# A change to a kernel

A Trainium2 kernel in raw Bass. Each change is traced through the code before it is run; then its result is given, and at the end why.

## The inputs

From the reference program:

~~~python
D_MODEL = 1024
BATCH = 1
SEQ = 1024
DEPTH = 1
DEC_BATCH = 8
DEC_SEQ = 8
PAST_LEN = 2048
PAGE_SIZE = 128
N_META = 16
N_HEADS = 16
HEAD_DIM = 64
N_KV_HEADS = 4
ATT_WIDTH = N_HEADS * HEAD_DIM
KV_WIDTH = N_KV_HEADS * HEAD_DIM
IDX_HEADS = 8
IDX_DIM = 64
TOPK_MAX = 256
Q_BLOCK = 128
GLA_HEADS = 4
GLA_DK = D_MODEL // 2 // GLA_HEADS
GLA_DV = D_MODEL // GLA_HEADS
GLA_KW = GLA_HEADS * GLA_DK
GLA_VW = GLA_HEADS * GLA_DV
GLA_GATE_RANK = 16
GLA_TAU = 16.0
GLA_CHUNK = 64
N_BRANCHES = 2
D_FF = 4 * D_MODEL
LN_EPS = 1e-5
DEEPNORM_ALPHA = (2 * DEPTH) ** 0.25
DEEPNORM_BETA = (8 * DEPTH) ** -0.25
IN_SIZES = (ATT_WIDTH, KV_WIDTH, KV_WIDTH, IDX_HEADS * IDX_DIM, IDX_DIM, IDX_HEADS,
            GLA_KW, GLA_KW, GLA_VW, GLA_VW, GLA_GATE_RANK, N_BRANCHES * D_MODEL)
IN_WIDTH = sum(IN_SIZES)
kernel_name = 'dsa_gla_gated_hybrid_step'
_drawn_inputs = setup_inputs
def setup_inputs(seed: int = 0) -> dict:
    key = jax.random.key(seed)
    ks = jax.random.split(key, 24)
    f32 = jnp.float32
    n_pages = PAST_LEN // PAGE_SIZE
    n_pool = (5 * DEC_BATCH * n_pages) // 4
    nrm = lambda kk, shape, scale=1.0: jax.random.normal(kk, shape, f32) * scale
    page_table = jax.random.permutation(ks[6], n_pool)[: DEC_BATCH * n_pages]
    page_table = page_table.reshape(DEC_BATCH, n_pages).astype(jnp.int32)
    return {
        'x_prompt': nrm(ks[0], (BATCH, SEQ, D_MODEL)),
        'x_sample': nrm(ks[1], (DEC_BATCH, DEC_SEQ, D_MODEL)),
        'cache_k': nrm(ks[2], (DEPTH, n_pool, PAGE_SIZE, N_KV_HEADS, HEAD_DIM)),
        'cache_v': nrm(ks[3], (DEPTH, n_pool, PAGE_SIZE, N_KV_HEADS, HEAD_DIM)),
        'cache_kidx': nrm(ks[4], (DEPTH, n_pool, PAGE_SIZE, IDX_DIM)),
        'state_gla': nrm(ks[5], (DEPTH, DEC_BATCH, GLA_HEADS, GLA_DK, GLA_DV)),
        'page_table': page_table,
        'meta_tokens': nrm(ks[7], (N_META, D_MODEL)),
        'ln_in_g': 1.0 + nrm(ks[8], (D_MODEL,), 0.02),
        'ln_in_b': nrm(ks[9], (D_MODEL,), 0.02),
        'w_in': nrm(ks[10], (DEPTH, D_MODEL, IN_WIDTH), D_MODEL ** -0.5),
        'w_gla_a2': nrm(ks[11], (DEPTH, GLA_GATE_RANK, GLA_KW), GLA_GATE_RANK ** -0.5),
        'b_gla_a': nrm(ks[12], (DEPTH, GLA_KW), 0.1),
        'gla_norm_g': 1.0 + nrm(ks[13], (DEPTH, GLA_DV), 0.02),
        'w_proj_attn': nrm(ks[14], (DEPTH, ATT_WIDTH, D_MODEL), ATT_WIDTH ** -0.5),
        'w_proj_gla': nrm(ks[15], (DEPTH, GLA_VW, D_MODEL), GLA_VW ** -0.5),
        'w_out': nrm(ks[16], (DEPTH, D_MODEL, D_MODEL), DEEPNORM_BETA * D_MODEL ** -0.5),
        'ln1_g': 1.0 + nrm(ks[17], (DEPTH, D_MODEL), 0.02),
        'ln1_b': nrm(ks[18], (DEPTH, D_MODEL), 0.02),
        'w_ff_up': nrm(ks[19], (DEPTH, D_MODEL, D_FF), D_MODEL ** -0.5),
        'w_ff_down': nrm(ks[20], (DEPTH, D_FF, D_MODEL), DEEPNORM_BETA * D_FF ** -0.5),
        'ln2_g': 1.0 + nrm(ks[21], (DEPTH, D_MODEL), 0.02),
        'ln2_b': nrm(ks[22], (DEPTH, D_MODEL), 0.02),
    }
def setup_inputs(seed=0):
    import zlib
    import numpy as np
    out = dict(_drawn_inputs(seed))
    spreads = {}
    factors = {'gla_norm_g': 24.468,
     'ln1_g': 2.737,
     'ln1_b': 2.785,
     'ln2_g': 7.604,
     'ln2_b': 7.785,
     'cache_k': 3.786,
     'cache_v': 2.982,
     'cache_kidx': 3.149}
    for name, (base, spread) in spreads.items():
        noise = np.random.default_rng([zlib.crc32(name.encode()), seed]).standard_normal(out[name].shape)
        drawn = base * np.exp(spread * noise) if base else spread * noise
        out[name] = jnp.asarray(drawn.astype(out[name].dtype))
    for name, factor in factors.items():
        out[name] = (out[name] * factor).astype(out[name].dtype)
    return out
~~~

## The kernel

This version passes the check below. Parts that the changes do not touch are left out, as marked.

~~~python
from contextlib import ExitStack
import numpy as np
import concourse.bass as bass
from concourse import mybir
F32 = mybir.dt.float32
F32R = mybir.dt.float32r
BF16 = mybir.dt.bfloat16
I32 = mybir.dt.int32
ALU = mybir.AluOpType
ACT = mybir.ActivationFunctionType
AX = mybir.AxisListType
P = 128
D = 1024
KC = D // P
# ... lines 15 to 17 left out
T = TP + TS
NT = -(-T // P)
N3 = T // 3
HD, NH, NKV, G = 64, 16, 4, 4
IH = 8
PAST, PAGE, NPG = 2048, 128, 16
NK = PAST + DS
TOPK = 256
GH, DK, DV, CH = 4, 128, 256, 64
# ... lines 27 to 30 left out
ALPHA = 2 ** 0.25
# ... lines 32 to 34 left out
UNIT = 2048
C_Q, C_K, C_V, C_QI, C_KI, C_GQ, C_GK, C_GV, C_OG, C_A1, C_GT = (
    0, 1024, 1280, 1536, 2048, 2120, 2632, 3144, 4168, 5192, 5208)
U_F1, U_Q, U_N, U_GATE, U_PA, U_PG, U_O, U_FF = 0, 4, 12, 21, 29, 33, 37, 41
# ... lines 39 to 64 left out
def halves_before(u):
    return sum((NT - 1 if is_natural(v) else 1) * (not is_filler(v)) for v in range(min(u, U_FF))) + max(u - U_FF, 0)
def evacs_before(u):
    return sum((NT if is_natural(v) else 2) * (not is_filler(v)) for v in range(u))
def rows_of(t):
    return min(P, T - t * P)
# ... lines 71 to 78 left out
def build(nc, x_all, cache_k, cache_v, cache_kidx, state, page_table, ln_p, w_stream, w_a2, b_a,
# ... lines 80 to 82 left out
    with top:
# ... lines 84 to 105 left out
        ps = top.enter_context(nc.psum_tensor("ps", [P, 8, 512], F32))
# ... lines 107 to 110 left out
        w_hi = sb("w_hi", [P, 2, UNIT], F32R)
        w_lo = sb("w_lo", [P, 2, UNIT], F32R)
        xt_hi = sb("xt_hi", [P, KC, T], F32R)
        xt_lo = sb("xt_lo", [P, KC, T], F32R)
# ... lines 115 to 173 left out
        res = sb("res", [P, NT, D])
        lg2, lb2 = sb("lg2", [P, D]), sb("lb2", [P, D])
# ... lines 176 to 178 left out
        w_split = sem("w_split")
        half_done, unit_done = sem("half_done"), sem("unit_done")
        evac = sem("evac")
# ... lines 182 to 228 left out
        ga_set, ga_in, ga_z, ga_step, ga_e, ga_ready = (
            sem(n) for n in ("ga_set", "ga_in", "ga_z", "ga_step", "ga_e", "ga_ready"))
# ... lines 231 to 233 left out
        pa_mm, pa_ev, pa_out = sem("pa_mm"), sem("pa_ev"), sem("pa_out")
# ... lines 235 to 239 left out
        l_tr, l_hi, l_lo = sem("l_tr"), sem("l_hi"), sem("l_lo")
# ... lines 241 to 255 left out
        def _(pool):
# ... lines 257 to 268 left out
            for n, (tile, compare, fill, pattern, mult) in enumerate(selects):
                if n:
                    pool.wait_ge(consts, n)
                pool.affine_select(out=tile, in_=tile, compare_op=compare, fill=fill, base=0,
                                   pattern=pattern, channel_multiplier=mult).then_inc(consts, 1)
            pool.wait_ge(consts, 7)
            def split(s, landed, used):
                pool.wait_ge(raw_in[s], landed)
                if used is not None:
                    pool.wait_ge(unit_done, used)
# ... lines 279 to 281 left out
                pool.tensor_tensor(w_lo[:, s, :], raw[:, s, :], w_hi[:, s, :].bitcast(F32),
                                   ALU.subtract).then_inc(w_split, 1)
            def shift(which, x, b, tiles):
                for t in tiles:
                    r = rows_of(t)
                    pool.wait_ge(n_g, NT * which + t + 1)
                    pool.tensor_tensor(x[:r, t, :], x[:r, t, :], b[:r, :], ALU.add).then_inc(n_h, 1)
# ... lines 289 to 300 left out
            pool.wait_ge(w_split, U_FF + 1)
# ... lines 302 to 307 left out
            pool.wait_ge(w_split, N_UNITS)
            shift(2, res, lb2, range(NT))
        @block.sync
        def _(sp):
            def load_unit(u, s, landed_before=None):
                if landed_before is not None:
                    sp.wait_ge(w_split, landed_before)
                src = w_stream[u, :, :] if isinstance(u, int) else \
                    w_stream[bass.ds(u, 1), :, :].rearrange("u p n -> (u p) n")
                sp.dma_start(raw[:, s, :], src).then_inc(raw_in[s], 16)
# ... lines 318 to 332 left out
            for t in range(NT):
                r = rows_of(t)
# ... lines 335 to 340 left out
            sp.wait_ge(evac, 4)
# ... lines 342 to 357 left out
            def dup_keys(dst, src_rows, done):
                for half in range(2):
                    d = dst[HD * half:HD * half + HD, :]
# ... lines 361 to 398 left out
            sp.wait_ge(evac, evacs_before(U_N + 1))
# ... lines 400 to 418 left out
            for i in range(NT):
                r = rows_of(i)
                for n in range(NKV):
# ... lines 422 to 429 left out
                    while u < U_PA + 3 and fill_unit_start(u - 3) < fills_by(4 * (j - 1)):
                        load_unit(u, u % 2, u - 1)
                        u += 1
            store_half(NH * NT - 1)
            load_units(u, U_PA + 3)
# ... lines 435 to 440 left out
            def load_k(gg):
                if gg >= 3:
                    sp.wait_ge(kt_tr, gg - 2)
# ... lines 444 to 450 stand in the diff
                for n2 in range(2):
                    for g in range(G):
                        head = G * (2 * j + n2) + g
                        sp.dma_start(
                            qblk[HD * n2:HD * n2 + HD, j, :, DS * head:DS * head + DS],
                            qT_d[HD * head:HD * head + HD, TP:T].rearrange("d (b t) -> d b t", t=DS)
# ... lines 457 to 462 stand in the diff
                    sp.wait_ge(att_tr, b)
                    load_att(b + 1)
                if b + 1 < DB:
# ... lines 466 to 477 left out
            def load_gates(dst, first, src2=None, dst2=None, base=0):
                for m in range(KC):
                    if m >= 2:
                        sp.wait_ge(evac, evacs_before(base) + m - 1)
                    sp.dma_start(dst[:, m % 2, :], gate_d[first + P * m:first + P * m + P, :]).then_inc(g_in[m % 2], 16)
# ... lines 483 to 491 left out
            sp.dma_start(a1T[:, :], a1_d).then_inc(ga_set, 16)
            sp.dma_start(wa2[:, :], w_a2).then_inc(ga_set, 16)
            sp.dma_start(ba[:, :], b_a.rearrange("(h p) -> p h", p=P), allow_slow_non_contiguous=True).then_inc(ga_set, 16)
            for h in range(GH):
# ... lines 496 to 500 left out
                cols = gvog_d[:, DV * h:DV * h + DV]
                sp.dma_start(gv[:, 0:8, :], cols[0:SEQ, :].rearrange("(t p) c -> p t c", p=P)).then_inc(ga_in, 16)
                sp.dma_start(gv[0:META, 8, :], cols[SEQ:TP, :]).then_inc(ga_in, 16)
                sp.dma_start(gvs[:, :], cols[TP:T, :]).then_inc(ga_in, 16)
                sp.dma_start(s0[:, :, :], state[:, h, :, :].rearrange("b p v -> p b v")).then_inc(ga_in, 16)
                for n, (i, at0, r) in enumerate([OT[8]] + OT[:8] + [OT[9]]):
# ... lines 507 to 509 left out
                    if n == 0:
                        sp.wait_ge(pa_ev, 6 * (h + 1))
# ... lines 512 to 514 left out
                        load_unit(U_PG + h, (U_PG + h) % 2, U_PG + h - 1)
# ... lines 516 to 535 left out
            sp.wait_ge(mg_lo, KC)
            sp.dma_start(res[:, 0:8, :], h_d[0:SEQ, :].rearrange("(t p) c -> p t c", p=P)).then_inc(res_in, 16)
            sp.dma_start(res[0:80, 8, :], h_d[SEQ:T, :]).then_inc(res_in, 16)
            sp.dma_start(lg2[:, :], ln_p[2:3, :].broadcast_to((P, D))).then_inc(ln2_in, 16)
# ... lines 540 to 542 left out
            sp.dma_start(lg2[:, :], ln_p[4:5, :].broadcast_to((P, D))).then_inc(ln2_in, 16)
            sp.dma_start(lb2[:, :], ln_p[5:6, :].broadcast_to((P, D))).then_inc(ln2_in, 16)
            with sp.Fori(0, (N_UNITS - 45) // 2) as i:
                for s in range(2):
                    load_unit(2 * i + 45 + s, 1 - s, 2 * i + 44 + s)
            for t in range(NT):
                sp.wait_ge(n_h, 2 * NT + t + 1)
                if t < 8:
                    sp.dma_start(y_p[P * t:P * t + P, :], res[:, t, :]).then_inc(misc_out, 16)
                else:
                    sp.dma_start(y_s, res[META:80, t, :]).then_inc(misc_out, 16)
            sp.wait_ge(misc_out, 16 * (6 + 9))
        @block.tensor
        def _(pe):
            def unit_f(s, ready, free):
                pe.wait_ge(w_split, ready)
                for c in range(2):
                    if free[c] is not None:
                        pe.wait_ge(evac, free[c])
                    for n in range(3):
                        out = ps[:, 3 * c + n, 0:N3]
                        cols = slice(N3 * n, N3 * n + N3)
                        for k in range(KC):
                            at0 = (KC * c + k) * P
                            hi, lo = w_hi[:, s, at0:at0 + P], w_lo[:, s, at0:at0 + P]
                            pe.matmul(out, hi, xt_hi[:, k, cols], start=k == 0, stop=False)
                            pe.matmul(out, hi, xt_lo[:, k, cols], start=False, stop=False)
                            last = pe.matmul(out, lo, xt_hi[:, k, cols], start=False, stop=k == KC - 1)
                    last.then_inc(unit_done if c else half_done, 1)
            def unit_n(s, ready, free, wait=None):
                pe.wait_ge(w_split, ready)
                for t in range(NT):
                    pe.wait_ge(evac, free + t)
                    r = rows_of(t)
                    out = ps[:r, t % 3, 0:256]
                    cols = slice(P * t, P * t + r)
# ... lines 579 to 583 left out
                    last.then_inc(unit_done if t == NT - 1 else half_done, 1)
# ... lines 585 to 608 left out
            pe.wait_ge(evac, 8)
# ... lines 610 to 655 left out
            pe.wait_ge(evac, evacs_before(U_N))
            unit_n(0, U_N + 1, evacs_before(U_N) - 2)
            pe.wait_ge(evac, evacs_before(U_N + 1))
            def fill(f):
                u, m, last_one = fill_unit(f)
                s = u % 2
                if m == 0:
                    pe.wait_ge(w_split, u + 1)
# ... lines 664 to 667 left out
                if f < 8 * NT:
                    r = rows_of(m)
                    out, cols = ps[:r, bank, 0:256], slice(P * m, P * m + r)
# ... lines 671 to 675 left out
                else:
                    out, cols = ps[:, bank, 0:N3], slice(N3 * (m % 3), N3 * (m % 3) + N3)
                    for k in range(KC):
                        at0 = (KC * (m // 3) + k) * P
                        hi, lo = w_hi[:, s, at0:at0 + P], w_lo[:, s, at0:at0 + P]
# ... lines 681 to 683 left out
                last.then_inc(unit_done if last_one else fill_mm, 1)
# ... lines 685 to 704 left out
            def tr(hh, j):
# ... lines 706 to 709 left out
                before = batches_before(hh, j % 2) + j // 2
                if before:
                    pe.wait_ge(pt_a if j == 1 else pt_v, before)
# ... lines 713 to 715 left out
            def av(hh, j):
                i, n = hh // NH, hh % NH // G
                r = rows_of(i)
# ... lines 719 to 823 left out
                        ptr(j + 1)
                    av(j)
            o_transposed(DB - 1)
            pe.wait_ge(d_pv, 3 * DB)
# ... lines 828 to 854 stand in the diff
                    i, at0, r = order[n]
                    e = 10 * h + n
                    if e >= 2:
                        pe.wait_ge(ga_am, e - 1)
# ... lines 859 to 861 left out
                    else:
                        for c in range(2):
                            cols = slice(at0 + CH * c, at0 + CH * c + CH)
                            pe.matmul(ps[CH * c:CH * c + CH, e % 2, 0:CH], kd[:, cols], gq[:, cols], start=True, stop=True)
                    pe.transpose(ps[:r, 2 + e % 2, 0:DK], gk[:, at0:at0 + r], ident[:, :]).then_inc(ga_at, 1)
                intra(0)
# ... lines 868 to 873 stand in the diff
                    pe.wait_ge(ga_kn, e + 1)
                    if n == 9:
                        pe.wait_ge(ga_q, h + 1)
# ... lines 877 to 882 left out
                        for half in range(4):
                            pe.wait_ge(ga_s, 26 * h + 17 + 2 * max(half - 1, 0))
                            for m in range(2):
                                b = 2 * half + m
                                last = pe.matmul(ps[:, 4 + half % 2, DV * m:DV * m + DV], kem[:, b, :], gvs[:, :],
# ... lines 888 to 895 stand in the diff
                        pe.wait_ge(ga_s, 26 * h)
                    if n == 0:
                        pe.matmul(ps[:, 4, 0:DV], ken[:r, e % 2, :], gv[:r, 8, :], start=True, stop=True).then_inc(ga_u, 1)
                    else:
                        for c in range(2):
                            rows = slice(CH * c, CH * c + CH)
# ... lines 902 to 908 left out
                    else:
                        for c in range(2):
                            rows = slice(CH * c, CH * c + CH)
# ... lines 912 to 925 left out
            for u in range(U_PG, U_O):
                e0 = evacs_before(u)
                unit_f(u % 2, u + 1, [e0 + c - 1 for c in range(2)])
            pe.wait_ge(evac, evacs_before(U_O))
            barrier(pe, 9)
            pe.wait_ge(mg_lo, KC)
            for u in range(U_O, U_FF):
                unit_n(u % 2, u + 1, evacs_before(u) - 2)
            for t in range(NT):
                if t == 0:
                    pe.wait_ge(evac, evacs_before(U_FF))
                if t >= 4:
                    pe.wait_ge(l_lo, t - 3)
                pe.wait_ge(n_h, NT + t + 1)
                transpose_tile(res[:, t, :], rows_of(t), 2 * (t % 4), l_tr)
            pe.wait_ge(l_lo, NT)
            barrier(pe, 10)
            def up(s, ready, free):
                pe.wait_ge(w_split, ready)
                for c in range(2):
                    if free is not None:
                        pe.wait_ge(f_relu, free + c)
                    for n in range(3):
                        out = ps[:, 3 * c + n, 0:N3]
                        cols = slice(N3 * n, N3 * n + N3)
                        for k in range(KC):
                            at0 = (KC * c + k) * P
                            hi, lo = w_hi[:, s, at0:at0 + P], w_lo[:, s, at0:at0 + P]
                            pe.matmul(out, hi, xt_hi[:, k, cols], start=k == 0, stop=False)
                            pe.matmul(out, hi, xt_lo[:, k, cols], start=False, stop=False)
                            last = pe.matmul(out, lo, xt_hi[:, k, cols], start=False, stop=k == KC - 1)
                    last.then_inc(unit_done if c else half_done, 1)
            def down(s, a, ready, hidden, adds):
                pe.wait_ge(w_split, ready)
                pe.wait_ge(f_lo, hidden)
                for m in range(2 * NT):
                    t, hf = m // 2, m % 2
                    r = rows_of(t)
# ... lines 964 to 968 left out
                    for k in range(2):
                        cols = slice(P * t, P * t + r)
                        w = slice(1024 * k + 512 * hf, 1024 * k + 512 * hf + 512)
                        pe.matmul(out, a_hi[:, a, k, cols], w_hi[:, s, w], start=k == 0, stop=False)
                        pe.matmul(out, a_lo[:, a, k, cols], w_hi[:, s, w], start=False, stop=False)
                        last = pe.matmul(out, a_hi[:, a, k, cols], w_lo[:, s, w], start=False, stop=k == 1)
                    last.then_inc(unit_done if m == 2 * NT - 1 else f_half, 1)
            up(1, U_FF + 1, None)
            up(0, U_FF + 2, 1)
            down(1, 0, U_FF + 3, 2, None)
            with pe.Fori(0, (FB - 2) // 2) as i:
                for o in range(2):
                    up(0, 4 * i + (U_FF + 4 + 2 * o), 4 * i + (2 * o + 3))
                    down(1, 1 - o, 4 * i + (U_FF + 5 + 2 * o), 4 * i + (4 + 2 * o), 36 * i + 18 * (o + 1))
            down(0, 1, N_UNITS, 2 * FB, 18 * (FB - 1))
        @block.scalar
        def _(act):
            def chunk_ready(c, halves, units):
                act.wait_ge(unit_done if c else half_done, units if c else halves)
# ... lines 988 to 996 stand in the diff
                        act.activation(small[:r, 2 + t % 2:3 + t % 2], small[:r, t % 2:t % 2 + 1], ACT.Sqrt).then_inc(n_std, 1)
                    if 1 <= t <= NT:
                        u = t - 1
                        r = rows_of(u)
# ... lines 1001 to 1008 stand in the diff
                        act.activation(xt_hi[:, :, P * u:P * u + r], src[:, :, :r], ACT.Copy).then_inc(ok, 1)
            norm(0, h_sb, tr_ok, hi_ok)
            barrier(act, 1)
            for e in range(8):
                u, c = e // 2, e % 2
                chunk_ready(c, u + 1, u + 1)
                dst = kT3[:, e, :] if e < 4 else stg[:, c, :]
                if e >= 6:
                    act.wait_ge(st_out[c], 16)
                act.activation(dst.rearrange("p (n m) -> p n m", m=N3), ps[:, 3 * c:3 * c + 3, 0:N3], ACT.Copy).then_inc(evac, 1)
                if e >= 4:
                    to_dram(e + 1, qiT_d[P * (e - 4):P * (e - 4) + P, :], dst, st_out[c])
# ... lines 1021 to 1046 left out
            def f_out(i, u0, per, n_before, dst, func):
                for s in range(2):
                    for c in range(2):
                        u = u0 + s
                        e = 4 * i + (evacs_before(u) + c)
                        chunk_ready(c, 2 * i + (halves_before(u) + 1), 2 * i + (u + 1))
                        act.wait_ge(st_out[c], 32 * i + 16 * (n_before + s))
                        act.activation(stg[:, c, :].rearrange("p (n m) -> p n m", m=N3),
                                       ps[:, 3 * c:3 * c + 3, 0:N3], func).then_inc(evac, 1)
                        rows = dst[bass.ds(512 * i + P * (2 * s + c), P), :]
# ... lines 1057 to 1059 left out
            for t in range(NT):
                r = rows_of(t)
                if t == NT - 1:
                    act.wait_ge(unit_done, U_N + 1)
                else:
                    act.wait_ge(half_done, halves_before(U_N) + t + 1)
                act.activation(vnat[:r, t, :], ps[:r, t % 3, 0:256], ACT.Copy).then_inc(evac, 1)
            for c in range(2):
                act.wait_ge(st_out[c], 16 * 10)
            def fill_out(f):
                u, m, last_one = fill_unit(f)
                if last_one:
                    act.wait_ge(unit_done, u + 1)
# ... lines 1073 to 1077 left out
                if f < 8 * NT:
                    r, wid = rows_of(m), 256
                    col = 256 * (u - U_N - 1)
                    dst = gvog_d[P * m:P * m + r, col:col + 256]
                else:
                    r, wid = P, N3
                    row = P * (2 * (u - U_GATE) + m // 3)
                    dst = gate_d[row:row + P, N3 * (m % 3):N3 * (m % 3) + N3]
# ... lines 1086 to 1088 left out
                act.dma_start(dst, fill_at[:r, s, 0:wid]).then_inc(fst_out[s], 16)
# ... lines 1090 to 1099 left out
            def q_split(j):
                r = rows_of(j // NKV)
# ... lines 1102 to 1105 left out
            def exp(hh):
                i = hh // NH
                r = rows_of(i)
                _, w, np_ = keys_of(i)
                act.wait_ge(mx_ok, hh + 1)
                part = pP[:r, hh % 2, 0:w * np_]
                act.activation(part, part, ACT.Exp, bias=mx[:r, hh % 2:hh % 2 + 1], scale=-1.0,
# ... lines 1113 to 1117 left out
            for hh in range(NH * NT):
                i = hh // NH
                r = rows_of(i)
# ... lines 1121 to 1134 left out
            def att_hi(i):
# ... lines 1136 to 1138 left out
                act.activation(xt_hi[:, :, P * i:P * i + r], src[:, :, :r], ACT.Copy).then_inc(hi_ok, 1)
# ... lines 1140 to 1174 left out
            act.activation(xt_hi[:, :, TP:T], attT[:, :, :], ACT.Copy).then_inc(hi_ok, 1)
            barrier(act, 6)
            def sigmoid(dst, m, per, n0):
                act.wait_ge(g_in[m % 2], n0 + per * (m // 2 + 1))
                act.activation(dst[:, m % 2, :], dst[:, m % 2, :], ACT.Sigmoid).then_inc(g_sig, 1)
            for c in range(2):
                sigmoid(gst, c, 16, 0)
            act.wait_ge(ga_set, 48)
            for h in range(GH):
                act.wait_ge(ga_lg, h + 1)
                act.activation(zz[:, :].rearrange("p (n m) -> p n m", m=N3), ps[:, 0:3, 0:N3], ACT.Identity,
# ... lines 1186 to 1220 left out
            for n in range(12):
# ... lines 1222 to 1225 left out
                if n >= 2:
# ... lines 1227 to 1229 left out
                    act.activation(xt_hi[:, :, at0:at0 + r], src[:, :, :r], ACT.Copy).then_inc(po_hi, 1)
            barrier(act, 8)
            for m in range(KC):
                sigmoid(gst2, m, 32, 64)
# ... lines 1234 to 1240 stand in the diff
                    chunk_ready(c, halves, units)
                    if lows is not None:
                        act.wait_ge(f_lo, lows + c)
                    act.activation(rl[:, c, :].rearrange("p (n m) -> p n m", m=N3), ps[:, 3 * c:3 * c + 3, 0:N3],
                                   ACT.Relu).then_inc(f_relu, 1)
                    act.wait_ge(f_sq, squares + c)
                    if used is not None:
                        act.wait_ge(unit_done, used)
                    act.activation(a_hi[:, a, c, :], rl[:, c, :], ACT.Copy).then_inc(f_hi, 1)
            hb = halves_before(U_FF)
            hidden(0, hb + 1, U_FF + 1, None, 1, None)
            hidden(1, hb + 2, U_FF + 2, 1, 3, None)
            with act.Fori(0, (FB - 2) // 2) as i:
                for o in range(2):
                    hidden(o, 2 * i + (hb + 3 + o), 4 * i + (U_FF + 4 + 2 * o), 4 * i + (3 + 2 * o),
                           4 * i + (5 + 2 * o), 4 * i + (U_FF + 3 + 2 * o))
# ... lines 1257 to 1265 stand in the diff
                            before(t)
                        for half in range(2):
                            dve.bn_stats(stats[:r, t % 2, half, :], x[:r, t, 512 * half:512 * half + 512])
                        dve.drain()
                        dve.bn_aggr(mv[:r, t % 2, :], stats[:r, t % 2, :, :])
                        dve.drain()
                        dve.tensor_scalar(small[:r, t % 2:t % 2 + 1], mv[:r, t % 2, 1:2], EPS, None, ALU.add).then_inc(n_var, 1)
                    if 1 <= t <= NT:
                        u = t - 1
                        r = rows_of(u)
                        inv = small[:r, 4 + u % 2:5 + u % 2]
                        dve.wait_ge(n_std, n0 + u + 1)
                        dve.reciprocal(inv, small[:r, 2 + u % 2:3 + u % 2])
                        dve.drain()
                        dve.tensor_scalar(small[:r, 6 + u % 2:7 + u % 2], mv[:r, u % 2, 0:1], inv, -1.0,
                                          ALU.mult, ALU.mult).then_inc(n_shift, 1)
                    if 2 <= t <= NT + 1:
                        u = t - 2
# ... lines 1284 to 1291 stand in the diff
                n = cols.stop - cols.start
                src = flat[:, 1024 * slot:1024 * slot + 1024].rearrange("p (k n) -> p k n", n=P)
                dve.tensor_tensor(xt_lo[:, :, cols], src[:, :, :n], xt_hi[:, :, cols].bitcast(F32),
                                  ALU.subtract).then_inc(ok, 1)
# ... lines 1296 to 1299 left out
            norm(0, h_sb, lg, x_landed, hi_ok, lo_ok)
            dve.memset(ssq[:, :, :], 0.0)
            dve.wait_ge(consts, 7)
            dve.tensor_reduce(delta[:, :], d8[:, :, :].rearrange("p i j -> p j i"), AX.X, ALU.add)
            dve.tensor_reduce(bsel[:, :], d8[:, :, :], AX.X, ALU.add)
# ... lines 1305 to 1307 left out
            dve.tensor_tensor(triS[:, :], delta[:, :], m8[:TS, :], ALU.mult)
            dve.drain()
            dve.tensor_reduce(small[:TS, 8:9], triS[:, :], AX.X, ALU.add)
            dve.drain()
            dve.tensor_scalar(triS[:, :], m8[:TS, :], small[:TS, 8:9], NEG, ALU.is_gt, ALU.mult)
            barrier(dve, 1)
            dve.memset(kiS[:, TP:1056].bitcast(F32), 0.0)
            for t in range(NT):
                r = rows_of(t)
# ... lines 1317 to 1319 left out
                dve.tensor_scalar(winat[:r, t, :], ps[:r, 6 + t % 2, 256 + HD:256 + HD + IH], IH ** -0.5, None, ALU.mult)
                dve.tensor_copy(relu[:r, t % 2, 0:384], ps[:r, 6 + t % 2, 0:384]).then_inc(kn_ok, 1)
            dve.wait_ge(ks_hi, 1)
            lower = slice(HD, P)
            dve.tensor_tensor(kiS[lower, 0:TP], relu[lower, 1, 0:TP], kiS[lower, 0:TP].bitcast(F32),
                              ALU.subtract).then_inc(ks_ok, 1)
            for i in range(1, 8):
# ... lines 1327 to 1331 left out
                for h in range(IH):
                    g = IH * (i - 1) + h
                    dve.wait_ge(ix_relu, g + 1)
                    if h == 0:
                        dve.tensor_scalar(acc, relu[:, g % 2, 0:L], winat[:, i, 0:1], None, ALU.mult).then_inc(ix_acc, 1)
                    else:
                        dve.wait_ge(ix_acc, g)
                        dve.scalar_tensor_tensor(acc, relu[:, g % 2, 0:L], winat[:, i, h:h + 1], acc,
                                                 ALU.mult, ALU.add).then_inc(ix_acc, 1)
                dve.drain()
                dve.tensor_tensor(acc[:, L - P:L], acc[:, L - P:L], tri[:, :], ALU.add)
            barrier(dve, 2)
            dve.wait_ge(sx_in, 16 * 16)
            for b in range(DB):
                dve.tensor_scalar(wb[:, b, :], delta[:, :], wsel[:, b:b + 1], IH ** -0.5, ALU.mult, ALU.mult)
# ... lines 1347 to 1365 left out
            dve.tensor_tensor(iscS[:, PAST:NK], iscS[:, PAST:NK], triS[:, :], ALU.add)
# ... lines 1367 to 1369 left out
            def as_float(dst, src):
                dve.tensor_scalar(low_m[:, :], src[:, :], 31, 0x7FFFFFFF, ALU.arith_shift_right, ALU.bitwise_and)
                dve.drain()
                dve.scalar_tensor_tensor(dst[:, :], low_m[:, :], -1, src[:, :], ALU.bitwise_xor, ALU.bitwise_xor)
# ... lines 1374 to 1379 left out
            with dve.Fori(0, 32):
# ... lines 1381 to 1384 left out
                for j, (x, m, r, n) in enumerate(sets):
                    dve.tensor_scalar(m, x, take[:r, j:j + 1].bitcast(F32), None, ALU.is_ge, ALU.add,
                                      accum_out=cnt[:r, j:j + 1])
                dve.drain()
                dve.tensor_scalar(low_m[:, :], cnt[:, :], float(TOPK), -1.0, ALU.is_ge, ALU.mult)
# ... lines 1390 to 1396 left out
            for j, (x, m, r, n) in enumerate(sets):
                dve.tensor_scalar(m, x, take[:r, j:j + 1].bitcast(F32), None, ALU.is_gt, ALU.add,
                                  accum_out=cnt[:r, j:j + 1])
            dve.drain()
            dve.tensor_scalar(need[:, :], cnt[:, :], -1.0, float(TOPK), ALU.mult, ALU.add)
            dve.drain()
            for j, (x, m, r, n) in enumerate(sets):
# ... lines 1404 to 1406 left out
                dve.tensor_tensor_scan(x, eq, eq, 0.0, ALU.add, ALU.max)
# ... lines 1408 to 1414 left out
                last, add = (m[:, n - P:n], tri[:, :]) if r == P else (m[:, PAST:NK], triS[:, :])
# ... lines 1416 to 1430 left out
            def masked_max(hh):
# ... lines 1432 to 1440 left out
                dve.tensor_tensor_reduce(out=v(pP[:r, hh % 2, 0:w * np_]), in0=ps[:r, bank:bank + np_, 0:w],
                                         in1=v(mask), scale=-HD ** -0.5, scalar=3e38, op0=ALU.add, op1=ALU.min,
                                         accum_out=mx[:r, hh % 2:hh % 2 + 1]).then_inc(mx_ok, 1)
            def evac_p(hh, j):
                i = hh // NH
                r, size = rows_of(i), min(4, (i + 2 if i < 8 else 1) - 4 * j)
# ... lines 1447 to 1454 left out
            def scale(hh):
                i, m = hh // NH, hh % NH
                r = rows_of(i)
# ... lines 1458 to 1464 left out
                dve.tensor_scalar(attn[:r, HD * m:HD * m + HD], ps[:r, 6, 0:HD], inv, None,
                                  ALU.mult).then_inc(o_ev, 1)
# ... lines 1467 to 1483 left out
            for b in range(DB):
                dve.tensor_scalar(esel[:, b, :, :], delta[:, None, :].broadcast_to((TS, NH, DS)), bsel[:, b:b + 1],
                                  None, ALU.mult)
            dve.drain().then_inc(d_set, 1)
            def att_lo(i):
                r = P if i < 8 else META
                cols = slice(P * i, P * i + r)
                dve.wait_ge(hi_ok, NT + i + 1)
                src = flat[:, 2560:3584].rearrange("p (k n) -> p k n", n=P)
                dve.tensor_tensor(xt_lo[:, :, cols], src[:, :, :r], xt_hi[:, :, cols].bitcast(F32),
# ... lines 1494 to 1499 left out
            def o_out(b):
                dve.wait_ge(d_ot, b + 1)
                for half in range(2):
                    rows = slice(HD * half, HD * half + HD)
# ... lines 1504 to 1508 left out
            for b in range(DB):
# ... lines 1510 to 1516 left out
                dve.tensor_scalar(mx[:, 1:2], mx[:, 0:1], -HD ** -0.5, None, ALU.mult).then_inc(d_mx, 1)
# ... lines 1518 to 1523 left out
                dve.tensor_scalar(pS[:, :], pS[:, :], small[:, 9:10], None, ALU.mult).then_inc(d_p, 1)
# ... lines 1525 to 1533 left out
                for n in range(NKV):
                    rows = slice(32 * n, 32 * n + 32)
# ... lines 1536 to 1540 left out
            dve.tensor_tensor(xt_lo[:, :, TP:T], attT[:, :, :], xt_hi[:, :, TP:T].bitcast(F32), ALU.subtract)
            barrier(dve, 6)
            def gated(m, base, g, dst, add=None, sig=0):
                e = evacs_before(base) + m
                u = base + m // 2
                if m % 2:
                    dve.wait_ge(unit_done, u + 1)
                else:
                    dve.wait_ge(half_done, halves_before(u) + 1)
                dve.wait_ge(g_sig, sig + m + 1)
                v = lambda a: a.rearrange("p (n m) -> p n m", m=N3)
                ins = dve.tensor_tensor(v(dst), ps[:, 3 * (m % 2):3 * (m % 2) + 3, 0:N3], v(g[:, m % 2, :]), ALU.mult)
                if add is not None:
                    dve.drain()
                    ins = dve.tensor_tensor(dst, dst, add[:, m % 2, :], ALU.add)
                ins.then_inc(evac, 1)
            def pa_gated(h, q):
# ... lines 1558 to 1564 stand in the diff
            dve.memset(reset[:, 0:SEQ].rearrange("p (c n) -> p c n", n=CH)[:, :, 0:1], 0.0)
            dve.memset(reset[:, SEQ:SEQ + 1], 0.0)
            dve.memset(reset[:, TP:T].rearrange("p (c n) -> p c n", n=DS)[:, :, 0:1], 0.0)
            dve.tensor_tensor(bd64[:, :].rearrange("p (b t) -> p b t", t=DS),
                              causal[:TS, :].rearrange("p (b t) -> p b t", t=DS),
# ... lines 1570 to 1582 stand in the diff
                for (a, z, n), at0 in zip(segs, (0, 16, 17)):
                    k = (z - a) // n
# ... lines 1585 to 1591 stand in the diff
                for a, z, n in segs:
                    v = bb[:, a:z].rearrange("p (c n) -> p c n", n=n)
# ... lines 1594 to 1607 stand in the diff
                for n in range(11):
                    if n < 10:
                        i, at0, r = order[n]
                        e = 10 * h + n
# ... lines 1612 to 1616 left out
                        dve.tensor_tensor(at[:r, e % 2, 0:wid], ps[:r, e % 2, 0:wid], m[:r, 0:wid], ALU.mult).then_inc(ga_am, 1)
# ... lines 1618 to 1624 left out
                    elif nn < 9:
                        dve.wait_ge(ga_u, 13 * h + nn + 1)
                        for c in range(2):
# ... lines 1628 to 1631 left out
                            dve.scalar_tensor_tensor(sx[:, (chunk + 1) % 4, :], sx[:, chunk % 4, :],
                                                     dec[:, chunk:chunk + 1],
                                                     ps[:, 4 + c, 0:DV], ALU.mult, ALU.add).then_inc(ga_s, 1)
                i, at0, r = order[9]
                dve.wait_ge(ga_kn, 10 * h + 10)
                dve.tensor_tensor(kem[:, :, :], ken[:TS, (10 * h + 9) % 2, :][:, None, :].broadcast_to((TS, DB, DK)),
                                  bsel[:, :].unsqueeze(2).broadcast_to((TS, DB, DK)), ALU.mult).then_inc(ga_q, 1)
                dve.wait_ge(ga_o, 10 * h + 10)
                for b in range(DB):
                    if b % 2 == 0:
                        dve.wait_ge(ga_u, 13 * h + 9 + b // 2 + 1)
                    dve.scalar_tensor_tensor(s0[:, b, :], s0[:, b, :], dec[:, 17 + b:18 + b],
                                             ps[:, 4 + (b // 2) % 2, DV * (b % 2):DV * (b % 2) + DV],
                                             ALU.mult, ALU.add).then_inc(ga_s, 1)
# ... lines 1646 to 1650 left out
            dve.tensor_scalar(ssq[:, :, :], ssq[:, :, :], 1.0 / DV, EPS, ALU.mult, ALU.add).then_inc(po_v, 1)
# ... lines 1652 to 1655 left out
            for n in range(12):
                if n < 10:
# ... lines 1658 to 1660 left out
                    for h in range(GH):
                        dve.scalar_tensor_tensor(o[:, h, :], o[:, h, :], ssq[:r, i, h:h + 1], gnb[:r, :], ALU.mult, ALU.mult)
                    dve.wait_ge(po_sl, n + 1)
                    dve.drain()
                    dve.tensor_tensor(oin[:r, n % 4, :], oin[:r, n % 4, :], ogin[:r, n % 4, :], ALU.mult).then_inc(po_ok, 1)
                if n >= 2:
                    i, at0, r = OT[n - 2]
                    dve.wait_ge(po_hi, n - 1)
                    lo_part(slice(at0, at0 + r), (n - 2) % 4, po_lo)
            barrier(dve, 8)
            for m in range(KC):
                gated(m, U_PG, gst2, merged[:, m, :], pst2, KC)
            barrier(dve, 9)
            for c in range(KC):
# ... lines 1675 to 1692 stand in the diff
                dve.tensor_tensor(rl[:, c, :], rl[:, c, :], rl[:, c, :], ALU.mult).then_inc(f_sq, 1)
            def low(c, a, his):
                dve.wait_ge(f_hi, his + c)
                dve.tensor_tensor(a_lo[:, a, c, :], rl[:, c, :], a_hi[:, a, c, :].bitcast(F32), ALU.subtract).then_inc(f_lo, 1)
            def sums(m0, m1, halves, units, first=False):
                for m in range(m0, m1):
                    t, hf = m // 2, m % 2
                    r = rows_of(t)
                    if m == 2 * NT - 1:
                        dve.wait_ge(unit_done, units)
                    else:
                        dve.wait_ge(f_half, halves + m)
                    dst = res[:r, t, 512 * hf:512 * hf + 512]
                    if first:
                        dve.scalar_tensor_tensor(dst, dst, ALPHA, ps[:r, 6 + m % 2, :], ALU.mult, ALU.add).then_inc(f_add, 1)
                    else:
                        dve.tensor_tensor(dst, dst, ps[:r, 6 + m % 2, :], ALU.add).then_inc(f_add, 1)
# ... lines 1710 to 1713 left out
            sums(0, 18, 1, U_FF + 3, True)
            with dve.Fori(0, (FB - 2) // 2) as i:
                for o in range(2):
# ... lines 1717 to 1719 left out
                    hv, uv = 34 * i + 17 * (o + 1) + 1, 4 * i + (U_FF + 5 + 2 * o)
# ... lines 1721 to 1728 left out
            norm(2, res, lg2, last_sums)
def tr_before(hh):
    return sum(batches_of(h // NH) for h in range(hh))
def _units(inp):
    def f_unit(w, c0, c1):
        parts = [w[:, c:c + P].reshape(KC, P, P).transpose(1, 0, 2) for c in (c0, c1)]
        return np.concatenate(parts, axis=1).reshape(P, UNIT)
    def n_unit(w, c0):
        return w[:, c0:c0 + 256].reshape(KC, P, 256).transpose(1, 0, 2).reshape(P, UNIT)
# ... lines 1738 to 1787 left out
~~~

## The check

Each version is built for the chip and then run in the instruction-level simulator with its race detector on. The run must end, and the outputs must be finite and agree with the reference within bounds. A version can fail by a data race, a semaphore race, a deadlock, NaN or inf, wrong values, a read of memory that it has not written, or a refusal by the build. The simulator fills memory that was never written with NaN and refuses most reads of bytes that still belong to an earlier tile.

## Change 1, to the kernel above

~~~diff
--- before.py
+++ after.py
@@ -444,7 +444,6 @@
                 load_pages(sp, kpg[:, gg % 3, :, :], cache_k, gg // 4, gg % 4, kg_in[gg % 3])
             for gg in range(3):
                 load_k(gg)
-            load_unit(U_PA + 3, (U_PA + 3) % 2, U_PA + 2)
             sp.wait_ge(d_set, 1)
             sp.wait_ge(misc_out, 16 * 6)
             for j in range(2):
@@ -457,6 +456,7 @@
                         ).then_inc(d_cst, 16)
             load_att(0)
             load_att(1)
+            load_unit(U_PA + 3, (U_PA + 3) % 2, U_PA + 2)
             for b in range(DB):
                 load_k(4 * b + 3)
                 if b >= 1 and b + 1 < NT:
@@ -828,27 +828,33 @@
             pe.wait_ge(d_pa, 2 * DB)
             att_tile(8)
             barrier(pe, 6)
-            pe.wait_ge(ga_set, 48)
+            def project(h, q):
+                s = (U_PA + h) % 2
+                if q == 0:
+                    pe.wait_ge(w_split, U_PA + h + 1)
+                if 6 * h + q >= 2:
+                    pe.wait_ge(pa_ev, 6 * h + q - 1)
+                out, cols = ps[:, 3 if q % 2 else 7, 0:N3], slice(N3 * (q % 3), N3 * (q % 3) + N3)
+                for k in range(KC):
+                    at0 = (KC * (q // 3) + k) * P
+                    hi, lo = w_hi[:, s, at0:at0 + P], w_lo[:, s, at0:at0 + P]
+                    pe.matmul(out, hi, xt_hi[:, k, cols], start=k == 0, stop=False)
+                    pe.matmul(out, hi, xt_lo[:, k, cols], start=False, stop=False)
+                    last = pe.matmul(out, lo, xt_hi[:, k, cols], start=False, stop=k == KC - 1)
+                last.then_inc(unit_done if q == 5 else pa_mm, 1)
             for h in range(GH):
-                if h:
+                project(h, 0)
+                project(h, 1)
+                if h == 0:
+                    pe.wait_ge(ga_set, 48)
+                else:
                     pe.wait_ge(ga_head, h)
                 for n in range(3):
                     last = pe.matmul(ps[:, n, 0:N3], wa2[:, DK * h:DK * h + DK], a1T[:, N3 * n:N3 * n + N3],
                                      start=True, stop=True)
                 last.then_inc(ga_lg, 1)
-                s = (U_PA + h) % 2
-                pe.wait_ge(w_split, U_PA + h + 1)
-                for q in range(6):
-                    if 6 * h + q >= 2:
-                        pe.wait_ge(pa_ev, 6 * h + q - 1)
-                    out, cols = ps[:, 5 + 2 * (q % 2), 0:N3], slice(N3 * (q % 3), N3 * (q % 3) + N3)
-                    for k in range(KC):
-                        at0 = (KC * (q // 3) + k) * P
-                        hi, lo = w_hi[:, s, at0:at0 + P], w_lo[:, s, at0:at0 + P]
-                        pe.matmul(out, hi, xt_hi[:, k, cols], start=k == 0, stop=False)
-                        pe.matmul(out, hi, xt_lo[:, k, cols], start=False, stop=False)
-                        last = pe.matmul(out, lo, xt_hi[:, k, cols], start=False, stop=k == KC - 1)
-                    last.then_inc(unit_done if q == 5 else pa_mm, 1)
+                for q in range(2, 6):
+                    project(h, q)
                 pe.wait_ge(ga_ready, h + 1)
                 order = [OT[8]] + OT[:8] + [OT[9]]
                 def intra(n):
@@ -868,6 +874,8 @@
                 for n in range(10):
                     i, at0, r = order[n]
                     e = 10 * h + n
+                    if n == 0:
+                        pe.wait_ge(pa_ev, 6 * (h + 1))
                     if n < 9:
                         intra(n + 1)
                     pe.wait_ge(ga_am, e + 1)
@@ -888,8 +896,6 @@
                                                  start=True, stop=True)
                             last.then_inc(ga_u, 1)
                         continue
-                    if n == 1:
-                        pe.wait_ge(pa_ev, 6 * (h + 1))
                     if n:
                         pe.wait_ge(ga_s, 26 * h + 2 * (n - 1) + 1)
                     elif h:
@@ -988,9 +994,9 @@
             def to_dram(e, dst, src, done):
                 act.wait_ge(evac, e)
                 act.dma_start(dst, src).then_inc(done, 16)
-            def norm(which, x, transposed=None, ok=None):
+            def norm(which, x, transposed=None, ok=None, lag=4):
                 n0 = NT * which
-                for t in range(NT + (4 if ok else 1)):
+                for t in range(NT + (lag if ok else 1)):
                     if t < NT:
                         r = rows_of(t)
                         act.wait_ge(n_var, n0 + t + 1)
@@ -1001,8 +1007,8 @@
                         act.wait_ge(n_shift, n0 + u + 1)
                         act.activation(x[:r, u, :], x[:r, u, :], ACT.Identity, bias=small[:r, 6 + u % 2:7 + u % 2],
                                        scale=small[:r, 4 + u % 2:5 + u % 2]).then_inc(n_z, 1)
-                    if ok and t >= 4:
-                        u = t - 4
+                    if ok and t >= lag:
+                        u = t - lag
                         r = rows_of(u)
                         act.wait_ge(transposed, u + 1)
                         src = flat[:, 1024 * (u % 4):1024 * (u % 4) + 1024].rearrange("p (k n) -> p k n", n=P)
@@ -1234,7 +1240,7 @@
             barrier(act, 9)
             for c in range(KC):
                 act.activation(xt_hi[:, c, :], merged[:, c, :], ACT.Copy).then_inc(mg_hi, 1)
-            norm(1, res, l_tr, l_hi)
+            norm(1, res, l_tr, l_hi, NT)
             barrier(act, 10)
             def hidden(a, halves, units, lows, squares, used):
                 for c in range(2):
@@ -1257,9 +1263,9 @@
             norm(2, res)
         @block.vector
         def _(dve):
-            def norm(which, x, g, before=None, hi=None, lo=None):
+            def norm(which, x, g, before=None, hi=None, lo=None, lag=4):
                 n0 = NT * which
-                for t in range(NT + (4 if lo else 2)):
+                for t in range(NT + (lag if lo else 2)):
                     if t < NT:
                         r = rows_of(t)
                         if before:
@@ -1284,8 +1290,8 @@
                         r = rows_of(u)
                         dve.wait_ge(n_z, n0 + u + 1)
                         dve.tensor_tensor(x[:r, u, :], x[:r, u, :], g[:r, :], ALU.mult).then_inc(n_g, 1)
-                    if lo and t >= 4:
-                        u = t - 4
+                    if lo and t >= lag:
+                        u = t - lag
                         dve.wait_ge(hi, u + 1)
                         lo_part(slice(P * u, P * u + rows_of(u)), u % 4, lo)
             def lo_part(cols, slot, ok):
@@ -1558,7 +1564,7 @@
                 dve.wait_ge(unit_done if q == 5 else pa_mm, U_PA + h + 1 if q == 5 else 5 * h + q + 1)
                 dve.wait_ge(g_sig, 2 * h + q // 3 + 1)
                 part = gst[:, q // 3, N3 * (q % 3):N3 * (q % 3) + N3]
-                dve.tensor_tensor(part, ps[:, 5 + 2 * (q % 2), 0:N3], part, ALU.mult).then_inc(pa_ev, 1)
+                dve.tensor_tensor(part, ps[:, 3 if q % 2 else 7, 0:N3], part, ALU.mult).then_inc(pa_ev, 1)
             dve.memset(reset[:, :], 1.0)
             dve.memset(qdm[:, :], 0.0)
             dve.drain()
@@ -1570,13 +1576,15 @@
                               bsel[:, :].unsqueeze(2).broadcast_to((TS, DB, DS)), ALU.mult)
             segs = [(0, SEQ, CH), (SEQ, TP, META), (TP, T, DS)]
             for h in range(GH):
+                pa_gated(h, 0)
                 dve.wait_ge(ga_z, h + 1)
                 dve.scalar_tensor_tensor(kd[:, :], zz[:, :], -1.0, zz[:, :], ALU.mult, ALU.min).then_inc(ga_step, 1)
+                pa_gated(h, 1)
                 dve.wait_ge(ga_e, 4 * h + 1)
                 dve.scalar_tensor_tensor(zz[:, :], zz[:, :], 0.0, kd[:, :], ALU.min, ALU.subtract)
                 dve.drain()
                 dve.tensor_tensor_scan(bb[:, :], reset[:, :], zz[:, :], 0.0, ALU.mult, ALU.add).then_inc(ga_step, 1)
-                pa_gated(h, 0)
+                pa_gated(h, 2)
                 dve.wait_ge(ga_in, 96 * (h + 1))
                 dve.wait_ge(ga_e, 4 * h + 2)
                 dve.scalar_tensor_tensor(gq[:, :], gq[:, :], DK ** -0.5, zz[:, :], ALU.mult, ALU.mult)
@@ -1585,7 +1593,7 @@
                     dve.tensor_copy(dec[:, at0:at0 + k].unsqueeze(2),
                                     zz[:, a:z].rearrange("p (c n) -> p c n", n=n)[:, :, n - 1:n])
                 dve.drain().then_inc(ga_step, 1)
-                pa_gated(h, 1)
+                pa_gated(h, 3)
                 dve.wait_ge(ga_e, 4 * h + 3)
                 dve.tensor_tensor(kd[:, :], gk[:, :], zz[:, :], ALU.mult)
                 dve.drain()
@@ -1594,14 +1602,13 @@
                     dve.tensor_tensor(zz[:, a:z].rearrange("p (c n) -> p c n", n=n),
                                       v[:, :, n - 1:n].broadcast_to((P, (z - a) // n, n)), v, ALU.subtract)
                 dve.drain().then_inc(ga_step, 1)
-                pa_gated(h, 2)
+                pa_gated(h, 4)
                 dve.wait_ge(ga_e, 4 * h + 4)
                 dve.tensor_tensor(gk[:, :], gk[:, :], zz[:, :], ALU.mult)
                 dve.tensor_copy(qdm[:, :].rearrange("p (b c) -> p b c", c=72)[:, :, 0:DS],
                                 gq[:, TP:T].rearrange("p (b t) -> p b t", t=DS))
                 dve.drain().then_inc(ga_ready, 1)
-                for q in range(3, 6):
-                    pa_gated(h, q)
+                pa_gated(h, 5)
                 order = [OT[8]] + OT[:8] + [OT[9]]
                 if h:
                     dve.wait_ge(ga_so, 32 * h)
@@ -1675,18 +1682,22 @@
                 dve.wait_ge(mg_hi, c + 1)
                 dve.tensor_tensor(xt_lo[:, c, :], merged[:, c, :], xt_hi[:, c, :].bitcast(F32), ALU.subtract).then_inc(mg_lo, 1)
             dve.wait_ge(res_in, 32)
-            for u in range(U_O, U_FF):
+            def onto_res(u, t):
+                r = rows_of(t)
+                if t == NT - 1:
+                    dve.wait_ge(unit_done, u + 1)
+                else:
+                    dve.wait_ge(half_done, halves_before(u) + t + 1)
+                dst = res[:r, t, 256 * (u - U_O):256 * (u - U_O) + 256]
+                dve.scalar_tensor_tensor(dst, dst, ALPHA, ps[:r, t % 3, 0:256], ALU.mult, ALU.add).then_inc(evac, 1)
+            for u in range(U_O, U_FF - 1):
                 for t in range(NT):
-                    r = rows_of(t)
-                    if t == NT - 1:
-                        dve.wait_ge(unit_done, u + 1)
-                    else:
-                        dve.wait_ge(half_done, halves_before(u) + t + 1)
-                    dst = res[:r, t, 256 * (u - U_O):256 * (u - U_O) + 256]
-                    dve.scalar_tensor_tensor(dst, dst, ALPHA, ps[:r, t % 3, 0:256], ALU.mult, ALU.add).then_inc(evac, 1)
-            dve.drain()
+                    onto_res(u, t)
+            def last_unit(t):
+                onto_res(U_FF - 1, t)
+                dve.drain()
             dve.wait_ge(ln2_in, 32)
-            norm(1, res, lg2, None, l_hi, l_lo)
+            norm(1, res, lg2, last_unit, l_hi, l_lo, NT)
             barrier(dve, 10)
             def square(c, relus):
                 dve.wait_ge(f_relu, relus + c)
~~~

### Trace

1. The hunks in order.
- SP: `load_unit(U_PA + 3, ...)` moves below `load_att(0)` and `load_att(1)` (raw slot 0, `raw_in[0]`).
- PE: the projection becomes `project(h, q)`. Trips 0 and 1 precede `ga_set`/`ga_head`; banks change from 5/7 to 7 (even q) and 3 (odd q).
- PE: `pa_ev >= 6*(h+1)` moves from n == 1 to n == 0, ahead of `intra(n + 1)`.
- ACT and DVE: `norm` gains `lag`; the second norm uses NT.
- DVE: `pa_gated` reads banks 7/3, and its six calls move earlier.
- DVE: the last U_O unit's evacuation becomes the `before` hook of `norm(1)`.

2. SP load. U_PA+3 = 36 and its slot is 0. `load_unit` waits `w_split >= 35`, so units 0..34 are split. Unit 34, the last user of raw slot 0, has therefore been read before the DMA overwrites it. Does something between the two places need unit 36? The visible reader of that unit is `project(3, 0)`, after barrier 6. The two `load_att` bodies are left out, but they serve attention. The load still precedes the batch loop, and unit 36 is needed only at head 3.

3. Counts. `project` signals `pa_mm` for q 0..4 and `unit_done` at q 5. `pa_gated` waits `pa_mm >= 5*h+q+1`, or `unit_done >= U_PA+h+1`. Head 0 gives pa_mm 1..5; head 3 gives 16..20. These agree. The bank formula `3 if q%2 else 7` is the same on PE and DVE.

4. Reuse inside a head. `project(h, q)` waits `pa_ev >= 6h+q-1`. For h=0, q=2 that is 1, so trip 0 has left bank 7. For q=3 it is 2, so trip 1 has left bank 3. For h=1, q=0 it is 5, so head 0's q=4 has left bank 7. For h=1, q=1 it is 6, so q=5 has left bank 3. Projections never overtake their own readers.

5. Can PE and DVE lock up? PE issues q0, q1 and the logits with no need of the current head's `pa_ev`. DVE takes q0 (`pa_mm` 5h+1), then waits `ga_z`, which ACT derives from `ga_lg`. PE reaches the logits without DVE's help in this head.
PE's q4 needs DVE's q2, placed before `ga_in` and `ga_e` 4h+2. PE's q5 needs DVE's q3, before `ga_e` 4h+3. ACT's exponentials need `ga_step`, signalled by DVE ahead of these points.
DVE's q4 precedes `ga_ready`; PE has issued q4 before waiting on `ga_ready`. DVE's q5 follows `ga_ready` and needs only PE's q5, already issued. PE's n == 0 wait of 6(h+1) is then met. No cycle among these lines.

6. The sigmoids. `pa_gated(h, 0)` now waits `g_sig >= 2h+1` before DVE signals `ga_step` of that head. For head 0, ACT issues both sigmoids before its head loop. For later heads ACT's sigmoids stand in left-out lines; a place after a `ga_step` wait in the new head would lock. The printed lines do not show such a place.

7. Bank 3 against transposes. `intra(n)` transposes into bank `2 + e % 2`. `intra(0)` has even e and uses bank 2; `intra(1)` is the first on bank 3 and now follows the n == 0 wait, so all six projection reads have finished. Bank 7 is not written between that wait and the old place.
At the end of a head, n=9 has its transpose in bank 3. PE waits `ga_kn >= 10h+10`, which signals `ken` made from that transpose, before going on to `project(h+1, 1)`. That hazard closes, and the old bank 5 hazard (DVE's s0 updates reading banks 4 and 5) is gone because bank 5 is no longer projected into.

8. Bank 7 across heads. `project(h+1, 0)` writes bank 7 before `ga_head`. Is there a reader of bank 7 from n=9? Banks 0..5 are taken by scores, transposes and updates, so the o outputs plausibly alternate 6 and 7. Their lines, and their reader, are left out.
The printed chain is: PE's half 2 waits `ga_s >= 26h+19`, half 3 waits 26h+21. DVE makes values past 17 only after `dve.wait_ge(ga_o, 10 * h + 10)`. If `ga_o` is counted by the o evacuation, bank 7 is free on every schedule. If PE counts it and n=9's o output is in bank 7, the read is ordered only by `ga_head`, now too late, and the PSUM collision warning of the Trainium skill's PSUM page would apply.
DVE's following `ga_u` wait would already imply PE's o matmul had finished, since the TensorE page says matmuls complete in program order. A separate `ga_o` wait thus carries information mainly in the first reading. This remains the open point.

9. `norm(1)` with lag 9. ACT runs t = 0..17. At t=9 it normalises tile 8, then takes hi(0). DVE at t=8 evacuates tile 8 of the last unit, bringing `evac` to `evacs_before(U_FF)`; only then may PE transpose. DVE's first lo is at t=9, after the last evacuation, so it does not wait for transposes that wait for it. With lag 4 that cycle would exist; NT breaks it.
At t=9 DVE signals shift(8) before lo(0); at t=10 it needs `n_z` of tile 8, which ACT issues before hi(0). PE t=4 needs `l_lo >= 1`; lo(0) depends only on transpose 0 and hi(0). The tail t=17 handles tile 8 in slot 0.

10. Data in that norm. `last_unit(t)` writes `res[:, t, 768:1024]`, then `dve.drain()`, then `bn_stats` reads tile t. Earlier units wrote other columns earlier on the same queue, before that drain. ACT touches tile t only after `n_shift`, so the removed drain leaves nothing bare. `unit_n` waits `e0-2+t`, met by evacuations 0..t-3; those depend on ACT and DVE norm steps, never on a later PE tile.

11. Operands. DVE reads one PSUM input per `tensor_tensor`; 368 fp32 columns are 1472 bytes, inside one bank. No buffer grows.

12. Weighing. Every visible count and order closes. The riskiest new access is the early write of bank 7 by `project(h+1, 0)`; the likely closer is `dve.wait_ge(ga_o, 10 * h + 10)` followed by the PE wait on `ga_s`. Were `ga_o` a PE count and n=9's o output in bank 7, a PSUM race would be met first. The forecast is a pass, with that race as the main alternative.

Verdict before the run: it passes the check (chance of passing: 64 in 100).

### Result

The version passed the check.

## Why change 1 passed

A near version deadlocked:

~~~text
DeadlockException: Deadlock detected!
simulate(): machine quiescent with 60 timeline(s) still parked — deadlock:
  core 0 I-160: parked on SemWait { wait: SyncWait { sync_type: semaphore, id: 118, ant_name: Some("n_g"), wait_mode: sem_ge_imm, wait_value: Some(13), wait_reg: None }, receive_overhead_ns: 35 }
  core 0 I-17247: parked on SemWait { wait: SyncWait { sync_type: semaphore, id: 105, ant_name: Some("evac"), wait_mode: sem_ge_imm, wait_value: Some(74), wait_reg: None }, receive_overhead_ns: 29 }
[cut]
~~~

From that version to this one:

~~~diff
--- before.py
+++ after.py
@@ -995,7 +995,7 @@
                 act.wait_ge(evac, e)
                 act.dma_start(dst, src).then_inc(done, 16)
-            def norm(which, x, transposed=None, ok=None):
+            def norm(which, x, transposed=None, ok=None, lag=4):
                 n0 = NT * which
-                for t in range(NT + (4 if ok else 1)):
+                for t in range(NT + (lag if ok else 1)):
                     if t < NT:
                         r = rows_of(t)
@@ -1008,6 +1008,6 @@
                         act.activation(x[:r, u, :], x[:r, u, :], ACT.Identity, bias=small[:r, 6 + u % 2:7 + u % 2],
                                        scale=small[:r, 4 + u % 2:5 + u % 2]).then_inc(n_z, 1)
-                    if ok and t >= 4:
-                        u = t - 4
+                    if ok and t >= lag:
+                        u = t - lag
                         r = rows_of(u)
                         act.wait_ge(transposed, u + 1)
@@ -1241,5 +1241,5 @@
             for c in range(KC):
                 act.activation(xt_hi[:, c, :], merged[:, c, :], ACT.Copy).then_inc(mg_hi, 1)
-            norm(1, res, l_tr, l_hi)
+            norm(1, res, l_tr, l_hi, NT)
             barrier(act, 10)
             def hidden(a, halves, units, lows, squares, used):
@@ -1264,7 +1264,7 @@
         @block.vector
         def _(dve):
-            def norm(which, x, g, before=None, hi=None, lo=None):
+            def norm(which, x, g, before=None, hi=None, lo=None, lag=4):
                 n0 = NT * which
-                for t in range(NT + (4 if lo else 2)):
+                for t in range(NT + (lag if lo else 2)):
                     if t < NT:
                         r = rows_of(t)
@@ -1291,6 +1291,6 @@
                         dve.wait_ge(n_z, n0 + u + 1)
                         dve.tensor_tensor(x[:r, u, :], x[:r, u, :], g[:r, :], ALU.mult).then_inc(n_g, 1)
-                    if lo and t >= 4:
-                        u = t - 4
+                    if lo and t >= lag:
+                        u = t - lag
                         dve.wait_ge(hi, u + 1)
                         lo_part(slice(P * u, P * u + rows_of(u)), u % 4, lo)
@@ -1698,5 +1698,5 @@
                 dve.drain()
             dve.wait_ge(ln2_in, 32)
-            norm(1, res, lg2, last_unit, l_hi, l_lo)
+            norm(1, res, lg2, last_unit, l_hi, l_lo, NT)
             barrier(dve, 10)
             def square(c, relus):
~~~

The weakest place is the fused last unit: `last_unit` now evacuates unit 40 inside `norm(1, ...)`, and PE must finish that unit before any transpose. `if lo and t >= lag`, with `NT` passed on DVE and ACT, keeps it right: all nine evacuations (DVE t = 0..8) precede the first `dve.wait_ge(hi, u + 1)` at t = 9.

With lag 4, DVE at t = 4 has evacuated tiles 0..4, signalled `n_g` for tile 2, and then waits for hi(0). ACT's hi(0) waits for `l_tr`, so for PE. PE is still in `unit_n`, waiting for a tile 5 evacuation that DVE has not reached.

The message fits. `n_g` 13 is Pool's `NT * which + t + 1` for tile 3, while DVE has reached 12. `evac` 74 is `free + t` at t = 8 if the U_PA units are fillers (`is_filler` is left out): 68 - 2 + 8, against 68 + 5 = 73. That PE match is therefore likely, not certain; ids 160 and 17247 are not named by engine.

The rule comes from the code: each engine's instructions wait in program order, so no wait may precede the increments its producer needs. Before the change, the evacuations formed a separate loop ahead of `norm`, which made lag 4 safe.

The trace in hindsight. The deciding step is 9: "With lag 4 that cycle would exist; NT breaks it." It placed PE at the transposes; by the 74, PE likely parks earlier, in `unit_n`.

Step 2 is false: "U_PA+3 = 36", "`w_split >= 35`", "units 0..34", "Unit 34" and "unit 36". `U_PA` is 29, so the unit is 32, the wait is 31, units 0..30 are split, and the last slot 0 user is unit 30. Slot 0 and the conclusion survive. Step 1's "its six calls move earlier" is false too: q 0 to 4 move earlier, while `pa_gated(h, 5)` stays the last call, still after `ga_ready`.

Steps 6 and 8 rested on left-out lines; the meaning of `ga_o` was a guess. Step 7 took from unseen lines that `ga_kn` follows the read of bank 3. The pass reports no fault there in the simulator; the chip is not run.

To carry over. When a loop that evacuates PSUM is folded into a later pipelined loop, check that every evacuation the producer needs stands before the first wait on that producer's following work, and recompute the pipeline lag on each engine.
